# A change to a kernel

A Trainium2 kernel in raw Bass for eight cores. Each change is traced through the code before it is run; then its result is given, and at the end why.

## The inputs

From the reference program:

~~~python
D_MODEL = 1024
BATCH = 8
SEQ = 4096
DEPTH = 1
CHUNK = 64
SUB = 16
N_SUB = CHUNK // SUB
HG_DK = 128
HG_HEADS = D_MODEL // HG_DK
HG_DV = D_MODEL // HG_HEADS
HG_WIDTH = HG_HEADS * HG_DK
HG_VWIDTH = HG_HEADS * HG_DV
CONV_WIDTH = D_MODEL
CONV_TAPS = 31
FFN_HIDDEN = -(-8 * D_MODEL // (3 * 256)) * 256
DEEPNORM_ALPHA = (2 * DEPTH) ** 0.25
DEEPNORM_BETA = (8 * DEPTH) ** -0.25
LN_EPS = 1e-5
IN_WIDTH = 2 * HG_WIDTH + 2 * HG_VWIDTH + 2 * CONV_WIDTH + 2 * D_MODEL
IN_SPLITS = [HG_WIDTH,
             2 * HG_WIDTH,
             2 * HG_WIDTH + HG_VWIDTH,
             2 * HG_WIDTH + 2 * HG_VWIDTH,
             2 * HG_WIDTH + 2 * HG_VWIDTH + CONV_WIDTH,
             2 * HG_WIDTH + 2 * HG_VWIDTH + 2 * CONV_WIDTH,
             2 * HG_WIDTH + 2 * HG_VWIDTH + 2 * CONV_WIDTH + D_MODEL]
kernel_name = "hgrn2_conformer_conv_gated_hybrid"
def setup_inputs(seed: int = 0) -> dict:
    key = jax.random.key(seed)
    ks = jax.random.split(key, 20)
    f32 = jnp.float32
    def nrm(k, shape, scale):
        return jax.random.normal(k, shape, f32) * scale
    return {
        "x": jax.random.normal(ks[0], (BATCH, SEQ, D_MODEL), f32),
        "w_in": nrm(ks[1], (DEPTH, D_MODEL, IN_WIDTH), D_MODEL ** -0.5),
        "lb_param": nrm(ks[2], (DEPTH + 1, HG_WIDTH), 0.1),
        "hg_norm_g": 1.0 + nrm(ks[3], (DEPTH, HG_DV), 0.01),
        "w_hg_out": nrm(ks[4], (DEPTH, HG_VWIDTH, D_MODEL), HG_VWIDTH ** -0.5),
        "conv_w": nrm(ks[5], (DEPTH, CONV_TAPS, CONV_WIDTH), CONV_TAPS ** -0.5),
        "conv_b": nrm(ks[6], (DEPTH, CONV_WIDTH), 0.01),
        "conv_ln_g": 1.0 + nrm(ks[7], (DEPTH, CONV_WIDTH), 0.01),
        "conv_ln_b": nrm(ks[8], (DEPTH, CONV_WIDTH), 0.01),
        "w_conv_out": nrm(ks[9], (DEPTH, CONV_WIDTH, D_MODEL), CONV_WIDTH ** -0.5),
        "w_out": nrm(ks[10], (DEPTH, D_MODEL, D_MODEL), D_MODEL ** -0.5 * DEEPNORM_BETA),
        "ln1_g": 1.0 + nrm(ks[11], (DEPTH, D_MODEL), 0.01),
        "ln1_b": nrm(ks[12], (DEPTH, D_MODEL), 0.01),
        "w_ffn_in": nrm(ks[13], (DEPTH, D_MODEL, 2 * FFN_HIDDEN), D_MODEL ** -0.5),
        "w_ffn_out": nrm(ks[14], (DEPTH, FFN_HIDDEN, D_MODEL), FFN_HIDDEN ** -0.5 * DEEPNORM_BETA),
        "ln2_g": 1.0 + nrm(ks[15], (DEPTH, D_MODEL), 0.01),
        "ln2_b": nrm(ks[16], (DEPTH, D_MODEL), 0.01),
    }
~~~

## The kernel

This version passes the check below. Parts that the changes do not touch are left out, as marked.

~~~python
import numpy as np
from contextlib import ExitStack
import concourse.bass as bass
import concourse.mybir as mybir
from concourse.bass_utils import run_bass_kernel_spmd
F32 = mybir.dt.float32
BF16 = mybir.dt.bfloat16
AF = mybir.ActivationFunctionType
ALU = mybir.AluOpType
D = 1024
NH = 8
FFN = 2816
# ... lines 13 to 19 left out
TS = 512
NT = SEQ // TS
NB = SEQ // 128
NSTEP = 4 * NT
TW = 158
CG = 16
UW = 33
PAGE = 128
NW1 = 12
# ... lines 29 to 35 stand in the diff
         (("P1", 0), ("P3", 2), ("P7", 0), ("P5", 1), ("P2", 0), ("P6", 0), ("P4", 0)) if n >= back]
F1SEQ += [("P3", NPB - 2), ("P5", NPB - 1), ("P3", NPB - 1)]
RAWAT = {"P1": 0, "P2": 1, "P4": 2}
# ... lines 39 to 45 stand in the diff
CSTEPS = NSTEP - 4
def conv_plan():
    units = []
# ... lines 49 to 89 left out
class Sbuf:
# ... lines 91 to 95 left out
    def at(self, name, off, shape, dt):
        nb = 4 if dt == F32 else 2
# ... lines 98 to 104 left out
def build_nc():
    nc = bass.Bass("TRN2", target_bir_lowering=False)
    def din(name, shape):
        return nc.dram_tensor(name, shape, F32, kind="ExternalInput").ap()
# ... lines 109 to 120 left out
    ws_d = nc.dram_tensor("ws", [128, (NWS + KH) * 512], BF16).ap()
    xtb_d = nc.dram_tensor("xtb", [NT, 128, 8, TS], BF16).ap()
# ... lines 123 to 127 left out
    A = Sbuf(nc)
    es = ExitStack()
    with es:
# ... lines 131 to 146 left out
        slots = [A.at(f"W{i}", wo + i * 8192, [128, 8, 512], BF16) for i in range(5)]
        ro = take(65536)
        xT = A.at("xT", ro, [128, NT, 8, TS], BF16)
# ... lines 150 to 176 left out
        def sub(start, end):
            c = [start]
            def f(name, shape, dt):
                nb = 4 if dt == F32 else 2
# ... lines 181 to 191 left out
        lnt = inR("lnt", [128, 4, D], F32)
# ... lines 193 to 226 left out
        def sem(name):
            return es.enter_context(nc.semaphore(name))
        p_f, p_q, p_t, p_a, p_og, p_k, p_o, p_v, p_m = [sem("p_" + n) for n in ("f", "q", "t", "a", "og", "k", "o", "v", "m")]
        p_g, p_c = sem("p_glu"), sem("p_conv")
        a_x0, a_f, a_q, a_og, a_ln, a_sq, a_v, a_e3, a_e2, a_m1, a_m2 = [
            sem("a_" + n) for n in ("x0", "f", "q", "og", "ln", "sq", "v", "e3", "e2", "m1", "m2")]
        a_sg, a_y, a_lb = sem("a_sg"), sem("a_y"), sem("a_lb")
        d_one, d_w8, d_w0, d_w1, d_x1, d_x2, d_cst, d_lb, d_z, d_smk = [
            sem("d_" + n) for n in ("one", "w8", "w0", "w1", "x1", "x2", "cst", "lb", "z", "smk")]
        d_kt, d_am, d_u, d_sc, d_ot, d_qp, d_k3, d_kb, d_q2, d_on = [
            sem("d_" + n) for n in ("kt", "am", "u", "sc", "ot", "qp", "k3", "kb", "q2", "on")]
        d_gu, d_y, d_u0, d_mk = sem("d_glu"), sem("d_y"), sem("d_u0"), sem("d_mask")
        o_e, o_r = sem("o_e"), sem("o_r")
        m_xw = [sem(f"m_xw{k}") for k in range(8)]
        m_s0 = [sem(f"m_s0{k}") for k in range(4)]
        m_s1 = [sem(f"m_s1{k}") for k in range(4)]
        m_sx1 = [sem(f"m_sx1{k}") for k in range(2)]
        m_sx2 = [sem(f"m_sx2{k}") for k in range(2)]
        m_pp, m_id, m_tab, m_lnt = sem("m_pp"), sem("m_id"), sem("m_tab"), sem("m_lnt")
        m_x = {t: sem(f"m_x{t}") for t in range(3, NT)}
        m_w1 = [sem(f"m_w1{k}") for k in range(5)]
        m_T = [sem(f"m_T{k}") for k in range(2)]
        m_y = [sem(f"m_y{k}") for k in range(3)]
        m_os = sem("m_os")
        m_cw = [sem("m_cw0"), sem("m_cw1")]
# ... lines 252 to 261 left out
        SECT = [("ma", 0), ("mb", 0), ("op", 0), ("m", 1), ("f1", 0)]
        for i in range(1, NT):
            SECT += [("op", i), ("f2", i - 1)] + ([("m", i + 1)] if i + 1 < NT else []) + [("f1", i)]
        SECT += [("f2", NT - 1)]
        def branches(what, j):
            return {"ma": (0,), "mb": (1,), "m": (1, 0) if j < 7 else (0, 1)}[what]
        def rows2(i):
            return (2, 3, 0, 1) if i else (0, 1, 2, 3)
        PUSE, PLIST, PBANK, PBEFORE, last_in = {}, [], {}, {}, {}
        emptied_by = {"a": 0, "d": 0}
        NMA = 18
        ring, f1ring = [0], {}
        def plan_bank(key, who, at=None):
            emptied_by[who] += 1
            n = len(PLIST)
            PUSE[key] = (n, who, emptied_by[who])
            PLIST.append(key)
            if n < NMA:
                b = 6 + n % 2
            else:
                b = (ring[0] if at is None else at) % 8
                ring[0] += at is None
            PBANK[key], PBEFORE[key] = b, last_in.get(b)
            last_in[b] = key
        for sc in SECT:
            i = sc[1]
            if sc[0] in ("ma", "mb", "m"):
                for j in range(8):
# ... lines 290 to 296 stand in the diff
                        plan_bank(("ht", i - 1, j - 3), "d")
            elif sc[0] == "op":
                for tb in range(4):
                    for nb in range(2):
                        plan_bank(("op", i, tb, nb), "d")
# ... lines 302 to 312 left out
            elif sc[0] == "f1":
                for jj in range(NFF):
                    plan_bank(("fg", i, jj), "a")
                    plan_bank(("fu", i, jj), "d")
                    if jj == 13 and i + 2 < NT:
                        plan_bank(("c1", i + 2), "a")
                        plan_bank(("c2", i + 2), "d")
            elif i == 0:
                for nb in range(2):
                    for tb in range(4):
                        plan_bank(("f2", i, tb, nb), "d")
            else:
                r = ring[0]
                ring[0] += 8
                for P in WPROD:
                    for q in range(2):
# ... lines 329 to 335 stand in the diff
            return PUSE[key][0] + 1
        def emptied(key):
# ... lines 338 to 345 left out
        WSEQ, WFINAL = [], []
        for sc in SECT:
# ... lines 348 to 357 left out
            elif sc[0] == "f1":
                for n in range(NPB):
                    WSEQ += [(sc, 10 + n), (sc, 200 + n)]
                    P, k = SUMSEQ[4 * n + 3]
                    WFINAL += [("1P4", i, n), ("1" + P, i, k)]
            elif i == 0:
                WSEQ += [(sc, b) for b in range(21, 27)]
                WFINAL += [("f2", i, 3, k // 3) for k in range(6)]
            else:
# ... lines 367 to 377 stand in the diff
        SLAT, MLAT = {}, {}
        for i in range(1, NT):
# ... lines 380 to 388 left out
        RAWROWS = {"B11": WPROD.index("P1") * KH, "B21": WPROD.index("P2") * KH, "B22": WPROD.index("P3") * KH, "B12": NWS}
        RAWPARTS = {}
        for k in range(2):
            up, low = RAWROWS[("B11", "B12")[k]], RAWROWS[("B21", "B22")[k]]
            RAWPARTS[21 + 3 * k] = [(0, up, 8)]
            RAWPARTS[22 + 3 * k] = [(0, up + 8, 3), (3, low, 5)]
# ... lines 395 to 401 stand in the diff
        a_p2, d_p2 = sem("a_p2"), sem("d_p2")
        LNSEQ = [("l1", 0, tb) for tb in range(4)]
        for i in range(1, NT):
            LNSEQ += [("l1", i, tb) for tb in range(4)] + [("l2", i - 1, tb) for tb in rows2(i - 1)]
# ... lines 406 to 412 stand in the diff
        d_mx, d_st, d_ln, d_cs, d_cn, d_s1, d_s2, d_b = [
            sem("d_" + n) for n in ("mx", "st", "ln", "cs", "cn", "s1", "s2", "b")]
        d_m2, d_r, d_se = sem("d_m2"), sem("d_r"), sem("d_se")
        o_e0, o_pw, o_nb, o_g, o_b, o_s1, o_s2 = [sem("o_" + n) for n in ("e0", "pw", "nb", "g", "b", "s1", "s2")]
        m_on, m_xT2 = sem("m_on"), sem("m_xT2")
        m_R = [sem(f"m_R{k}") for k in range(2)]
        m_cp = [sem(f"m_cp{k}") for k in range(4)]
        m_o = [sem(f"m_o{k}") for k in range(2)]
        def h_of(i):
            return xT2 if i == NT - 1 else hT
        def hidden_done(e, i):
# ... lines 424 to 426 left out
            else:
                e.wait_ge(p_p2, filled(("1P3", i, NPB - 1)))
                e.wait_ge(*emptied(("1P3", i, NPB - 1)))
# ... lines 430 to 432 left out
        def x_here(e, t):
            if t == 0:
                e.wait_ge(a_x0, 8)
            elif t < 3:
                e.wait_ge((d_x1, d_x2)[t - 1], 2)
            else:
                e.wait_ge(m_x[t], 32)
# ... lines 440 to 451 left out
        def tensor_program(e):
# ... lines 453 to 456 left out
            def c_units(units):
                for u in units:
# ... lines 459 to 462 left out
                    if kind == "g":
                        q, blk = divmod(n, NB)
                        W = slots[SLOT1[8 + q]]
# ... lines 466 to 477 left out
                    else:
# ... lines 479 to 483 left out
                        for gr in range(4):
                            for tail in range(2):
                                for j in range(4):
                                    cl, ti = g * CG + gr * 4 + j, (gr * 4 + j) * TW
                                    inst = e.matmul(
                                        ps[32 * j:32 * j + NB, gr * 128:gr * 128 + (30 if tail else 128)],
                                        lhsT=u_[:, cl // 4, (0 if tail else 1):(0 if tail else 1) + NB, cl % 4],
# ... lines 491 to 499 stand in the diff
                    inst.then_inc(p_p2, 1)
            def w_here(n):
                e.wait_ge(*WARRIVE[n])
                return slots[WSLOT[n]]
            def pair_product(i, P, n):
                key, h = ("1" + P, i, n), h_of(i)
                if P in RAWAT:
                    W = quarter(w_here(WIDX[("f1", i), 10 + n]), RAWAT[P])
                else:
                    g = SUMAT[P, n]
                    W = quarter(w_here(WIDX[("f1", i), 200 + g // 4]), g % 4)
# ... lines 511 to 513 left out
                else:
                    m = {"P5": 0, "P6": 1, "P7": 2, "P4": 3}[P]
                    e.wait_ge(d_ht, 4 * (i - 1) + {"P7": 1, "P5": 2, "P6": 3, "P4": 4}[P])
# ... lines 517 to 533 left out
            def conv_sums(i):
                pa, pb = pbank(("c1", i)), pbank(("c2", i))
                e.wait_ge(*before(("c1", i)))
# ... lines 537 to 544 left out
                    e.matmul(pa, lhsT=ones1024[:], rhs=scb[0][:], start=True, stop=True).then_inc(p_p2, 1)
                    e.matmul(pb, lhsT=ones1024[:], rhs=scb[1][:], start=True, stop=True).then_inc(p_p2, 1)
            def tail(s, k):
# ... lines 548 to 554 stand in the diff
            for _ in range(NWARM):
                e.matmul(pst[:, 3584:3712], lhsT=ones128[:], rhs=ones128[:], start=True, stop=True)
            for kc in range(8):
# ... lines 558 to 671 left out
            for sc in SECT[1:]:
                i = sc[1]
                if sc[0] in ("mb", "m"):
                    for j in range(8):
                        n = WIDX[sc, j]
                        W = w_here(n)
# ... lines 678 to 691 stand in the diff
                            conv_sums(1)
                elif sc[0] == "op":
                    e.wait_ge(d_mx, 8 * (i + 1))
                    Ws = [w_here(WIDX[sc, b]) for b in (8, 9)]
                    for tb in range(4):
                        for nb in range(2):
# ... lines 698 to 703 left out
                elif sc[0] == "f1" and i > 0:
                    for tb in range(4):
                        e.wait_ge(*emptied(("ht", i, tb)))
# ... lines 707 to 710 left out
                elif sc[0] == "f1":
                    halves = True
                    for jj in range(NFF):
                        if jj % 2 == 0:
                            W = w_here(WIDX[sc, 10 + jj // 2])
# ... lines 716 to 722 left out
                        for t0, t1 in ((0, 256), (256, 512)) if jj == 0 and halves else ((0, 512),):
                            if jj == 0:
                                for tb in range(t0 // 128, t1 // 128):
                                    e.wait_ge(*emptied(("ht", i, tb)))
# ... lines 727 to 734 left out
                elif i == 0:
                    for nb in range(2):
                        Ws = [w_here(WIDX[sc, 21 + 3 * nb + g]) for g in range(3)]
                        for tb in range(4):
                            key = ("f2", i, tb, nb)
                            e.wait_ge(*before(key))
                            hidden_done(e, 0)
                            chain(pbank(key), [(actb[:, kc, tb * 128:(tb + 1) * 128], Ws[kc // 8][:, kc % 8, :])
                                               for kc in range(NFF)]).then_inc(p_p2, 1)
                else:
                    for m, P in enumerate(WPROD):
                        for g in range(m * KH // 8, ((m + 1) * KH - 1) // 8 + 1):
                            w_here(WIDX[sc, 100 + g])
                        for q in range(2):
                            key = (P, i, q)
                            e.wait_ge(*before(key))
                            if P == "P1":
                                e.wait_ge(d_ml, MLAT["C22", i, KH // 2])
                                e.wait_ge(*emptied(("1P3", i, KH // 2)))
                            elif P in ("P4", "P2"):
                                hidden_done(e, i)
                            else:
                                e.wait_ge(d_sw, 4 * (i - 1) + {"P6": 2, "P7": 3, "P5": 1, "P3": 4}[P])
                            for kc in range(KH):
                                r = m * KH + kc
                                W = slots[WSLOT[WIDX[sc, 100 + r // 8]]]
# ... lines 761 to 771 left out
        def scalar_program(e):
# ... lines 773 to 795 left out
            def conv_mean(i):
                e.wait_ge(p_p2, filled(("c1", i)))
                if i >= 2:
                    e.wait_ge(d_b, 2 * (i - 1))
                e.activation(out=cmean[:], in_=pbank(("c1", i)), func=AF.Copy).then_inc(a_p2, 1)
# ... lines 801 to 810 left out
            def rows_bf16(i, tb):
                n = 4 * i + tb
                e.wait_ge(d_ln, 2 * n + 2)
                if n >= 2:
                    e.wait_ge(p_p2, filled(("ht", (n - 2) // 4, (n - 2) % 4)))
                e.activation(out=hb[n % 2][:], in_=Rb[i % 2][:, tb, :], func=AF.Copy).then_inc(a_hb, 1)
            def copy_bank(P, i, n):
# ... lines 818 to 822 left out
                elif n >= 1:
                    e.wait_ge(d_ml, MLAT["C11" if P == "P1" else "C21", i, n - 1])
# ... lines 825 to 832 left out
            def gate_psum(i, n):
                e.wait_ge(p_p2, filled(("1P3", i, n)))
                if n >= 1:
                    e.wait_ge(*emptied(("1P3", i, n - 1)))
                e.activation(out=gate12[:], in_=pbank(("1P3", i, n))[:, 0:256], func=AF.Silu).then_inc(a_sl, 1)
            def rows_scaled(i, tb):
                r = Rb[i % 2][:, tb, :]
                e.wait_ge(o_nb, L2AT[i, tb] + 1)
                e.activation(out=r, in_=r, func=AF.Identity, scale=stt_[tb][:, 15:16],
                             bias=stt_[tb][:, 16:17]).then_inc(a_ni, 1)
# ... lines 843 to 849 left out
            for kc in range(8):
                e.wait_ge(m_xw[kc], 16)
                e.activation(out=xT[:, 0, kc, :], in_=stg01[:, kc, 0:512], func=AF.Copy).then_inc(a_x0, 1)
# ... lines 853 to 1021 left out
        def vector_program(e):
            def c_units(units):
                for kind, n in units:
# ... lines 1025 to 1039 left out
                    elif n % 2 == 1:
# ... lines 1041 to 1043 left out
                        e.tensor_scalar(out=yst[n % 3][:, :, ::-1], in0=ps.rearrange("p (a b) -> p a b", a=4), scalar1=0.5,
                                        scalar2=None, op0=ALU.mult, op1=ALU.bypass).then_inc(d_y, 1)
            def conv_shift(i, j):
                e.wait_ge(m_cp[j // 2], 16 * (i + 1))
                e.tensor_scalar(out=conv_scratch(i, 0, j), in0=cpre[:, j, :], scalar1=cb[:, j:j + 1], scalar2=None,
                                op0=ALU.add, op1=ALU.bypass).then_inc(d_cs, 1)
            def conv_var(i):
                m2, var = (scr[4], scr[5]) if i else (scr[0], scr[1])
                e.wait_ge(*emptied(("c1", i)))
                e.tensor_tensor(out=m2[:], in0=cmean[:], in1=cmean[:], op=ALU.mult).then_inc(d_m2, 1)
# ... lines 1054 to 1062 left out
            def row_sums(i):
# ... lines 1064 to 1067 left out
                for tb in range(4):
                    e.wait_ge(*emptied(("ht", i, tb)))
# ... lines 1070 to 1074 left out
            def pair_sums(n):
                k = WIDX[("f1", 0), 10 + n]
                W = slots[WSLOT[k]][:].rearrange("p a b -> p (a b)")
# ... lines 1078 to 1089 left out
            def add_bank(P, i, n):
# ... lines 1091 to 1094 left out
                e.tensor_tensor(out=c[:], in0=c[:], in1=pbank(key), op=ALU.add).then_inc(d_p2, 1)
            def hidden_sum(C, i, n):
# ... lines 1097 to 1099 left out
                e.tensor_tensor(out=actb[:, j, t:t + 256], in0=c[:, 0:256], in1=c[:, 256:512], op=ALU.mult).then_inc(d_ml, 1)
            def hidden_psum(i, n):
                e.wait_ge(a_sl, SLAT["C12", i, n])
                e.tensor_tensor(out=actb[:, 2 * n, 256:512], in0=gate12[:], in1=pbank(("1P3", i, n))[:, 256:512],
                                op=ALU.mult).then_inc(d_p2, 1)
            def conv_norm(i, j):
                e.wait_ge(a_c, 2 * i + 2)
                e.wait_ge(a_cq, 8 * i + 8)
                e.scalar_tensor_tensor(out=cpre[:, j, :], in0=cpre[:, j, :], scalar=cb[:, j:j + 1], in1=cmean[:],
                                       op0=ALU.add, op1=ALU.subtract).then_inc(d_cn, 1)
                e.wait_ge(d_cn, 2 * (8 * i + j) + 1)
                e.tensor_tensor(out=cpre[:, j, :], in0=cpre[:, j, :], in1=crstd[:], op=ALU.mult).then_inc(d_cn, 1)
            def row_stats(what, i, tb):
                n, st, R = LNAT[what, i, tb], stt_[tb], Rb[i % 2]
                if (what, i) == ("l2", NT - 1):
                    e.wait_ge(d_se, 4)
                    e.bn_stats(out=st[:, 6:12], in_=R[:, tb, 512:1024]).then_inc(d_st, 2)
                else:
                    for q in range(2):
                        e.bn_stats(out=st[:, q * 6:q * 6 + 6], in_=R[:, tb, q * 512:(q + 1) * 512]).then_inc(d_st, 1)
                e.wait_ge(d_st, 4 * n - 2)
                e.bn_aggr(out=st[:, 12:14], in_=st[:, 0:12]).then_inc(d_st, 1)
                e.wait_ge(d_st, 4 * n - 1)
                e.tensor_scalar(out=st[:, 14:15], in0=st[:, 13:14], scalar1=(4.0 if what == "l1" else 1.0) * LN_EPS,
                                scalar2=None, op0=ALU.add, op1=ALU.bypass).then_inc(d_st, 1)
            def row_norm(i, tb):
                n, st, r = LNAT["l1", i, tb], stt_[tb], Rb[i % 2][:, tb, :]
                e.wait_ge(m_lnt, 16)
                e.scalar_tensor_tensor(out=r, in0=r, scalar=st[:, 12:13], in1=lnt[:, 0, :], op0=ALU.subtract,
                                       op1=ALU.mult).then_inc(d_ln, 1)
                e.wait_ge(d_ln, 2 * (4 * i + tb) + 1)
                e.wait_ge(o_pw, n)
                e.scalar_tensor_tensor(out=r, in0=r, scalar=st[:, 15:16], in1=lnt[:, 1, :], op0=ALU.mult,
                                       op1=ALU.add).then_inc(d_ln, 1)
            def rows_centred(tb):
                r = Rb[1][:, tb, :]
                e.wait_ge(d_st, 4 * LNAT["l2", NT - 1, tb])
                e.scalar_tensor_tensor(out=r, in0=r, scalar=stt_[tb][:, 12:13], in1=lnt[:, 2, :], op0=ALU.subtract,
                                       op1=ALU.mult).then_inc(d_r, 1)
            def rows_spread(tb, c):
                r = Rb[1][:, tb, c]
                e.wait_ge(o_pw, LNAT["l2", NT - 1, tb])
                e.scalar_tensor_tensor(out=r, in0=r, scalar=stt_[tb][:, 15:16], in1=lnt[:, 3, c], op0=ALU.mult,
                                       op1=ALU.add).then_inc(d_r, 1)
# ... lines 1144 to 1155 left out
            def weight_sum(k):
                T3, T1, T2 = Tsum
                if k == 0:
                    for b in range(21, 27):
                        e.wait_ge(*WARRIVE[WIDX[("f2", 0), b]])
# ... lines 1161 to 1171 left out
                else:
                    e.wait_ge(d_tw, 3)
                    e.wait_ge(p_p2, filled(("f2", 0, 3, 0)))
# ... lines 1175 to 1190 left out
            def part_out(P, i, q):
                key, R = (P, i, q), Rb[i % 2]
# ... lines 1193 to 1218 left out
            def tail(s, k):
                what, j = TAIL.get((s, k), ("", 0))
                if what == "m":
                    e.wait_ge(*emptied(("mg", 0, j, 0)))
                    e.wait_ge(p_p2, filled(("my", 0, j, 0)))
                    e.scalar_tensor_tensor(out=part[:, j, :], in0=part[:, j, :], scalar=1.0, in1=pbank(("my", 0, j, 0)),
                                           op0=ALU.add, op1=ALU.mult).then_inc(d_p2, 1)
# ... lines 1226 to 1373 left out
            for sc in SECT[1:]:
                i = sc[1]
                if sc[0] in ("mb", "m"):
                    for j in range(8):
                        order = branches(sc[0], j)
                        terms = []
                        for k, c in enumerate(order):
# ... lines 1381 to 1383 left out
                            e.scalar_tensor_tensor(out=scr[n % 4][:], in0=scr[n % 4][:], scalar=1.0, in1=pbank(("my", i, j, c)),
                                                   op0=ALU.add, op1=ALU.mult).then_inc(d_p2, 1)
# ... lines 1386 to 1391 left out
                        e.tensor_tensor(out=mixed[:, j, :], in0=terms[0], in1=terms[1], op=ALU.add).then_inc(d_mx, 1)
# ... lines 1393 to 1401 left out
                elif sc[0] == "op":
# ... lines 1403 to 1405 left out
                    R = Rb[i % 2]
                    e.wait_ge(m_R[i % 2], 64 * (i // 2 + 1))
                    for tb in range(4):
                        for nb in range(2):
                            key, r = ("op", i, tb, nb), R[:, tb, nb * 512:(nb + 1) * 512]
                            e.wait_ge(p_p2, filled(key))
                            e.scalar_tensor_tensor(out=r, in0=r, scalar=2.0 * ALPHA, in1=pbank(key), op0=ALU.mult,
                                                   op1=ALU.add).then_inc(d_p2, 1)
# ... lines 1414 to 1444 left out
                elif sc[0] == "f1":
                    nxt = i + 2
                    for jj in range(NFF):
                        e.wait_ge(*emptied(("fg", i, jj)))
                        e.wait_ge(p_p2, filled(("fu", i, jj)))
                        e.tensor_tensor(out=actb[:, jj, :], in0=scr[jj % 3][:], in1=pbank(("fu", i, jj)),
                                        op=ALU.mult).then_inc(d_p2, 1)
# ... lines 1452 to 1462 left out
                else:
                    R = Rb[i % 2]
                    if i == 0:
                        weight_sum(0)
                        weight_sum(1)
                        for nb in range(2):
                            for tb in range(4):
                                key, r = ("f2", i, tb, nb), R[:, tb, nb * 512:(nb + 1) * 512]
                                e.wait_ge(p_p2, filled(key))
                                e.wait_ge(d_ln, 2 * tb + 2)
                                e.wait_ge(a_hb, tb + 1)
                                e.scalar_tensor_tensor(out=r, in0=r, scalar=ALPHA, in1=pbank(key), op0=ALU.mult,
# ... lines 1475 to 1484 stand in the diff
                    else:
                        act_sums(i, (0, 1))
                        for P in WPROD:
                            for q in range(2):
                                part_out(P, i, q)
                                if P == "P1" and q == 1:
                                    act_sums(i, (2,))
                                if P == "P4" and q == 1:
                                    act_sums(i, (3,))
                                if i < NT - 1 and P in ("P2", "P6"):
                                    row_norm(i + 1, q + 2 * (P == "P6"))
                                if i == NT - 2 and P in ("P5", "P3"):
                                    rows_back(NT - 1, q + 2 * (P == "P3"))
                                if i == NT - 1 and P in ("P2", "P7"):
                                    tb = q + 2 * (P == "P7")
                                    e.wait_ge(*emptied((P, i, q)))
                                    e.bn_stats(out=stt_[tb][:, 0:6], in_=R[:, tb, 0:512]).then_inc(d_se, 1)
                                if P in ("P5", "P3"):
                                    e.wait_ge(*emptied((P, i, q)))
                                    row_stats("l2", i, q + 2 * (P == "P5"))
# ... lines 1505 to 1522 stand in the diff
                    if b in (2, 9):
                        e.wait_ge(d_w0, 4)
# ... lines 1525 to 1540 left out
            def row_shift(i, tb):
                st = stt_[tb]
                e.wait_ge(o_pw, LNAT["l2", i, tb])
                e.tensor_scalar(out=st[:, 16:17], in0=st[:, 12:13], scalar1=st[:, 15:16], scalar2=-1.0, op0=ALU.mult,
                                op1=ALU.mult).then_inc(o_nb, 1)
            def row_scale(i, tb, c):
                n, r = L2AT[i, tb] + 1, Rb[i % 2][:, tb, c]
                e.wait_ge(a_ni, n)
                e.tensor_tensor(out=r, in0=r, in1=lnt[:, 2, c], op=ALU.mult).then_inc(o_g, 1)
            def row_offset(i, tb, c):
                n, r = L2AT[i, tb] + 1, Rb[i % 2][:, tb, c]
                e.wait_ge(o_g, n)
                e.tensor_tensor(out=r, in0=r, in1=lnt[:, 3, c], op=ALU.add).then_inc(o_b, 1)
# ... lines 1554 to 1557 left out
            for s in range(NSTEP):
                t = s % NT
                glus = sum(u[0] == "g" for u in CUNITS[:len(LEAD) + sum(len(h[w]) for h in CPLAN[:s] for w in h)])
                while xq and 4 + 2 * (10 - len(xq)) < glus:
# ... lines 1562 to 1567 left out
                    e.dma_start(out=xT[:, t_, 4 * k:4 * k + 4, :], in_=xt_d[t_, :, 4 * k:4 * k + 4, :]).then_inc(m_x[t_], 16)
                if s >= 1:
                    e.wait_ge(a_f, s + 1)
                    for _ in range(2):
                        if w1q and (s // NT, glus // NB) >= (0, 0) and \
                                s >= {10: 8, 4: 8, 11: 16, 6: 16}.get(w1q[0][0], 0) and \
                                glus >= {3: 32, 5: 64, 7: 96}.get(w1q[0][0], 0):
# ... lines 1575 to 1581 stand in the diff
                            e.dma_start(out=w2b_d[b, :, k * 2048:(k + 1) * 2048],
                                        in_=w2_d[b, :, k * 2048:(k + 1) * 2048]).then_inc(m_cw[b >= 9], 16)
                        else:
                            h = KH * 256
                            to = list(RAWROWS.values())[b - NCAST] * 512 + k * h
                            of = (b - NCAST) * 2 * h + k * h
                            e.dma_start(out=ws_d[:, to:to + h], in_=w2f_d[:, of:of + h]).then_inc(m_cf, 16)
# ... lines 1589 to 1609 left out
                e.tensor_tensor(out=r[:, :, 0:8:2], in0=E[:, :, 0:8:2], in1=E[:, :, 1:8:2], op=ALU.mult).then_inc(o_r, 1)
                cast(1)
            for sc in SECT[2:]:
# ... lines 1613 to 1620 left out
                elif sc[0] == "f2":
                    whole = slice(0, D)
                    if i == NT - 1:
# ... lines 1624 to 1635 stand in the diff
                            row_shift(i, tb)
                            row_scale(i, tb, whole)
                            row_offset(i, tb, whole)
        def sync_program(e):
            def load_w(n):
                sc, b = WSEQ[n]
                if b >= 100:
                    load_parts(n)
                    return
                c0, c1 = (0, 4096)
                if sc[0] == "f1" and sc[1]:
                    c1 = 3072
                elif sc[0] == "ma":
                    c1 = 2048
                elif sc[0] == "mb":
                    c0 = 2048
                if WPRIOR[n] is not None:
                    slot_free(n)
                if b >= 21:
                    e.wait_ge(m_cf, 16 * 8)
                    for at, row, rows in RAWPARTS[b]:
                        e.dma_start(out=slots[WSLOT[n]][:, at:at + rows, :].rearrange("p a b -> p (a b)"),
# ... lines 1658 to 1664 stand in the diff
                if WSEQ[WPRIOR[n]][0] == ("f2", 0):
                    if WSEQ[WPRIOR[n]][1] in (22, 23):
                        e.wait_ge(m_wt, 32)
                    else:
                        e.wait_ge(d_tw, 3)
                if WSEQ[WPRIOR[n]][0] == ("f1", 0):
                    e.wait_ge(d_fs, 4 * (WSEQ[WPRIOR[n]][1] - 9))
            def load_parts(n):
                w = slots[WSLOT[n]][:].rearrange("p a b -> p (a b)")
                slot_free(n)
                if WSEQ[n][1] >= 200:
                    g = WSEQ[n][1] - 200
                    for k in range(2):
                        e.wait_ge(m_fs[k], 64 * (6 - k))
                    e.dma_start(out=w, in_=wf_d[:, g * 4096:(g + 1) * 4096]).then_inc(m_w[WSLOT[n]], 16)
                else:
                    g = WSEQ[n][1] - 100
                    cols = min(8, NWS - 8 * g) * 512
                    e.wait_ge(m_wt, 32)
                    e.wait_ge(m_wu, 48)
                    e.dma_start(out=w[:, 0:cols], in_=ws_d[:, g * 4096:g * 4096 + cols]).then_inc(m_w[WSLOT[n]], 16)
            def store_pair_sums(n):
                for q, P in enumerate(("P5", "P6", "P7", "P3")):
                    if q == 0:
                        e.wait_ge(d_fs, 4 * n + 4)
                    g = SUMAT[P, n]
                    e.dma_start(out=wf_d[:, g * 1024:(g + 1) * 1024], in_=Fst[n % 2][:, q]).then_inc(m_fs[n % 2], 16)
            def store_sums():
                for k, P in enumerate(("P7", "P5", "P6")):
                    r = WPROD.index(P) * KH
# ... lines 1695 to 1697 left out
            def store_in_place():
                e.wait_ge(d_tw, 4)
                for b, a, z, P, r in SUMROWS:
                    r += WPROD.index(P) * KH
                    e.dma_start(out=ws_d[:, r * 512:(r + z - a) * 512],
                                in_=slots[WSLOT[WIDX[("f2", 0), b]]][:, a:z, :].rearrange("p a b -> p (a b)")).then_inc(m_wt, 16)
# ... lines 1704 to 1713 left out
            def load_x(i):
                e.wait_ge(m_xs, 16 * (NT - 1))
                e.dma_start(out=xT2[:], in_=xtb_d[i]).then_inc(m_xT2, 16)
# ... lines 1717 to 1732 left out
            def store_rows(i, tb):
                e.wait_ge(o_b, L2AT[i, tb] + 1)
# ... lines 1735 to 1755 left out
            for s in range(NSTEP + 1):
# ... lines 1757 to 1763 left out
                if s == NSTEP - 4:
                    e.wait_ge(p_g, 4 * NB)
                    load_w(1)
                    e.wait_ge(p_v, NSTEP - 4)
                    load_on(0)
                c_units(CPLAN[s]["f"])
# ... lines 1770 to 1778 stand in the diff
                        load_cpre(0, q)
                for w in ("og", "k", "k2", "v"):
                    c_units(CPLAN[s][w])
                for k in range(3):
                    what, j = TAIL.get((s, k), ("", 0))
                    if what == "m" and j < 6:
                        load_w(j + 2)
                if s == NSTEP - 2:
                    load_w(8)
                    load_w(9)
                if s == NSTEP - 1:
                    load_on(1)
                    e.wait_ge(p_v, NSTEP - 1)
                    for tb in range(4):
# ... lines 1793 to 1800 stand in the diff
                load_cpre(1, q)
            for n0, (sc, b) in enumerate(WSEQ):
# ... lines 1803 to 1812 left out
                if sc == ("op", 0) and b == 8:
                    e.wait_ge(d_mx, 8)
                    e.dma_start(out=lnt[:].rearrange("p a b -> p (a b)"), in_=lnp_d).then_inc(m_lnt, 16)
# ... lines 1816 to 1824 left out
                if sc[0] == "f1":
                    if i == 0:
                        store_pair_sums(b - 10)
                    if b in (11, 13, 15, 17) and 1 <= i < NT - 1:
                        e.wait_ge(m_o[(i - 1) % 2], 64 * ((i - 1) // 2 + 1))
# ... lines 1830 to 1832 left out
                if sc[0] == "op" and b == 8 and 1 <= i < NT - 1:
                    if i == 1:
                        e.wait_ge(m_fs[0], 64 * 6)
                    else:
                        e.wait_ge(p_p2, filled(("1P5", i - 1, NPB - 1)))
# ... lines 1838 to 1845 left out
                if sc[0] == "m" and i >= 2 and i + 1 < NT and b == 1:
                    if i == 2:
                        e.wait_ge(m_wu, 48)
                    else:
                        e.wait_ge(p_p2, filled(("P3", i - 2, 1)))
                    for q in range(4):
                        load_cpre(i + 1, q)
                if sc[0] == "m" and i >= 2 and b in (4, 5, 6, 7):
                    store_rows(i - 2, rows2(i - 2)[b - 4])
# ... lines 1855 to 1867 stand in the diff
            return W[:].rearrange("p a b -> p (a b)")[:, k * 1024:(k + 1) * 1024].rearrange("p (a x c) -> p a x c", a=4, x=2)
        def squares_added(i, n):
# ... lines 1870 to 1872 left out
        def conv_add(e, s1, s2, i, j):
# ... lines 1874 to 1881 left out
            e.tensor_tensor(out=cmean[:], in0=cpre[:, 0, :] if j == 1 else cmean[:], in1=cpre[:, j, :],
                            op=ALU.add).then_inc(s1, 1)
# ... lines 1884 to 1886 left out
            e.tensor_tensor(out=crstd[:], in0=scr[3][:] if j == 1 else crstd[:], in1=scr[3 + j % 3][:],
                            op=ALU.add).then_inc(s2, 1)
# ... lines 1889 to 1924 left out
        w2.append(np.concatenate([h.reshape(8, 128, 256).transpose(1, 0, 2).reshape(128, 2048) for h in halves], axis=1))
    for nb in range(2):
# ... lines 1927 to 1930 left out
        w2.append(np.concatenate([q.transpose(2, 0, 1, 3).reshape(128, 1024) for q in quarters], axis=1))
# ... lines 1932 to 1962 left out
~~~

## The check

Each version is built for the chip and then run in the instruction-level simulator with its race detector on. The run must end, and the outputs must be finite and agree with the reference within bounds. A version can fail by a data race, a semaphore race, a deadlock, NaN or inf, wrong values, a read of memory that it has not written, or a refusal by the build. The simulator fills memory that was never written with NaN and refuses most reads of bytes that still belong to an earlier tile. The race detector takes semaphore waits and drains, with what follows from them, as order. Queue order serves between TensorE's matmuls and transposes, except in the row-tile case below; on another engine it does not order a compute instruction's write after an earlier compute instruction's read, whatever the distance. It also counts as data races, when nothing orders them, two engines on one PSUM bank and 32-partition quadrant, reads included; two matmuls from different row tiles of one tiling mode into one bank and quadrant; and two Pool instructions in which different Q7 cores both read or both write the same 16 partitions, the cores being counted from each operand's start partition. A wait on an engine's compute instruction covers its earlier compute instructions. Most reads of SBUF or PSUM bytes last written under another tensor's name are refused, padding included.

## Change 1, to the kernel above

~~~diff
--- before.py
+++ after.py
@@ -29,7 +29,7 @@
 NWARM = 40
 NW2 = 21
 KH = NFF // 2
-WPROD = ("P1", "P4", "P2", "P6", "P7", "P5", "P3")
+WPROD = ("P1", "P4", "P6", "P7", "P5", "P2", "P3")
 NWS = len(WPROD) * KH
 NPB = NFF // 2
 F1SEQ = [(P, n - back) for n in range(NPB) for P, back in
@@ -39,7 +39,7 @@
 SUMSEQ = [k for k in F1SEQ if k[0] not in RAWAT]
 SUMAT = {k: n for n, k in enumerate(SUMSEQ)}
 NCAST = 21
-NCASTS = NCAST + 4
+CASTS_BY = [max(0, min(NCAST, (s - 4) * NCAST // 20)) + max(0, min(4, s - 27)) for s in range(NSTEP + 1)]
 PP_N = 52
 TAB_N = 128 * 1266
 SLOT1 = {0: 0, 1: 1, 8: 4, 2: 2, 9: 3, 3: 4, 4: 0, 10: 1, 5: 3, 6: 2, 11: 4, 7: 1}
@@ -290,7 +290,7 @@
                     for c in branches(sc[0], j):
                         plan_bank(("mg", i, j, c), "a")
                         plan_bank(("my", i, j, c), "d")
-                    if (sc[0], j) in (("ma", 1), ("mb", 6)):
+                    if (sc[0], j) in (("ma", 2), ("mb", 6)):
                         plan_bank(("c1", int(sc[0] == "mb")), "a")
                         plan_bank(("c2", int(sc[0] == "mb")), "d")
                     if sc[0] == "m" and 3 <= j < 7:
@@ -329,7 +329,7 @@
                         plan_bank((P, i, q), "d", r + {"P4": 0, "P2": 2, "P7": 6}.get(P, 4) + q)
                         if i == NT - 2 and P in ("P5", "P3"):
                             tb = q + 2 * (P == "P3")
-                            plan_bank(("ht", NT - 1, tb), "d", r + 2 + q)
+                            plan_bank(("ht", NT - 1, tb), "d", r + (0 if P == "P5" else 2) + q)
         def pbank(key):
             return bank(PBANK[key])
         def filled(key):
@@ -367,11 +367,13 @@
                 WSEQ += [(sc, 100 + g) for g in range((NWS + 7) // 8)]
                 WFINAL += [(WPROD[min(8 * g + 7, NWS - 1) // KH], i, 1) for g in range((NWS + 7) // 8)]
         WIDX = {w: n for n, w in enumerate(WSEQ)}
-        WSLOT = ([0, 4] * 4 + [0, 4, 2, 1] * 2 + [5, 6, 2, 1, 0, 4] * 64)[:len(WSEQ)]
+        WSLOT = ([0, 4] * 4 + [0, 4, 2, 1, 2, 1, 0, 4] + [5, 6, 2, 1, 0, 4] * 64)[:len(WSEQ)]
+        WLOW = (12, 13)
         WPRIOR = [max((k for k in range(8 if 8 <= n < 16 else 0, n) if WSLOT[k] == WSLOT[n]), default=None)
-                  for n in range(len(WSEQ))]
+                  if n not in WLOW else None for n in range(len(WSEQ))]
         m_w = {i: sem(f"m_w{i}") for i in (0, 1, 2, 4, 5, 6)}
         m_wh = {i: sem(f"m_wh{i}") for i in (0, 4)}
+        m_wl = {i: sem(f"m_wl{i}") for i in (2, 1)}
         m_wt, m_wu, m_cf, m_xs = [sem(n) for n in ("m_wt", "m_wu", "m_cf", "m_xs")]
         d_tw, d_sw, d_ht, d_fs, d_ml, a_sl = [sem(n) for n in ("d_tw", "d_sw", "d_ht", "d_fs", "d_ml", "a_sl")]
         m_fs = [sem(f"m_fs{k}") for k in range(2)]
@@ -395,7 +397,7 @@
             RAWPARTS[23 + 3 * k] = [(0, low + 5, 6)]
         WARRIVE, come = {}, {}
         for n in range(len(WSEQ)):
-            way = (m_wh if 8 <= n < 16 and WSLOT[n] in m_wh else m_w)[WSLOT[n]]
+            way = (m_wl if n in WLOW else m_wh if 8 <= n < 16 and WSLOT[n] in m_wh else m_w)[WSLOT[n]]
             come[way.name] = come.get(way.name, 0) + 16 * len(RAWPARTS.get(WSEQ[n][1], (0,)))
             WARRIVE[n] = way, come[way.name]
         p_p2 = sem("p_p2")
@@ -406,7 +408,7 @@
         LNSEQ += [("l2", NT - 1, tb) for tb in rows2(NT - 1)]
         L2AT = {(i, tb): 4 * i + n for i in range(NT) for n, tb in enumerate(rows2(i))}
         LNAT = {k: n + 1 for n, k in enumerate(LNSEQ)}
-        TAIL = {(NSTEP - 3, 0): ("m", 0), (NSTEP - 3, 1): ("m", 1), (NSTEP - 2, 0): ("c", 0), (NSTEP - 2, 1): ("m", 2),
+        TAIL = {(NSTEP - 3, 0): ("m", 0), (NSTEP - 3, 1): ("m", 1), (NSTEP - 2, 0): ("m", 2), (NSTEP - 2, 1): ("c", 0),
                 (NSTEP - 1, 0): ("m", 3), (NSTEP - 1, 1): ("m", 4), (NSTEP, 0): ("m", 5), (NSTEP, 1): ("m", 6),
                 (NSTEP, 2): ("m", 7)}
         a_hb, a_ni, a_cq, a_c, a_un = [sem("a_" + n) for n in ("hb", "ni", "cq", "c", "un")]
@@ -491,9 +493,9 @@
                                         rhs=T[:, ti + 128:ti + 158] if tail else T[:, ti:ti + 128],
                                         start=not tail, stop=bool(tail))
                         inst.then_inc(p_c, 1)
-            def merge_group(i, j, c, W):
+            def merge_group(i, j, c, W, half):
                 x_, o_, u_ = (xT2, on2, un) if i else (xT[:, 0], on0, un)
-                Wh = W[:].rearrange("p a b -> p (a b)")[:, c * 2048:(c + 1) * 2048].rearrange("p (a b) -> p a b", b=256)
+                Wh = W[:].rearrange("p a b -> p (a b)")[:, half * 2048:(half + 1) * 2048].rearrange("p (a b) -> p a b", b=256)
                 for key, cols, src in ((("mg", i, j, c), 0, x_), (("my", i, j, c), 128, (o_, u_)[c])):
                     e.wait_ge(*before(key))
                     inst = chain(pbank(key), [(Wh[:, kc, cols:cols + 128], src[:, kc, :]) for kc in range(8)])
@@ -548,7 +550,7 @@
                 what, j = TAIL.get((s, k), ("", 0))
                 if what == "m":
                     e.wait_ge(m_on, 16)
-                    merge_group(0, j, 0, w_here(WIDX[("ma", 0), j]))
+                    merge_group(0, j, 0, w_here(WIDX[("ma", 0), j]), 0)
                 elif what == "c":
                     conv_sums(0)
             e.wait_ge(d_one, 1)
@@ -678,14 +680,14 @@
                         if sc[0] == "mb":
                             if j == 0:
                                 e.wait_ge(a_un, 8)
-                            merge_group(0, j, 1, W)
+                            merge_group(0, j, 1, W, int(n not in WLOW))
                         else:
                             if j == 0:
                                 e.wait_ge(a_un, 8 * (i + 1))
                                 e.wait_ge(m_xT2, 16 * i)
                                 e.wait_ge(m_on, 16 * (i + 1))
                             for c in branches("m", j):
-                                merge_group(i, j, c, W)
+                                merge_group(i, j, c, W, c)
                             if 3 <= j < 7:
                                 transpose_rows(i - 1, j - 3)
                         if sc[0] == "mb" and j == 6:
@@ -1475,10 +1477,10 @@
                                                        op1=ALU.add).then_inc(d_p2, 1)
                                 if nb == 0 and tb == 0:
                                     weight_sum(2)
-                                if (nb, tb) in ((0, 1), (0, 2), (1, 0), (1, 1)):
-                                    row_norm(1, 2 * nb + tb - (not nb))
                                 if nb == 0 and tb == 3:
                                     weight_sum(3)
+                                if nb == 1:
+                                    row_norm(1, tb)
                                 if nb == 1:
                                     e.wait_ge(*emptied(key))
                                     row_stats("l2", i, tb)
@@ -1505,18 +1507,12 @@
                                 if i == NT - 1 and (P, q) == ("P3", 0):
                                     rows_centred(0)
                     if sc == ("f2", NT - 1):
-                        r3 = R[:, 3, :]
                         e.wait_ge(d_r, 1)
                         rows_spread(0, slice(0, D))
                         rows_centred(1)
                         e.wait_ge(d_r, 3)
                         for h in range(2):
                             rows_spread(1, slice(h * 512, h * 512 + 512))
-                        c = slice(512, D)
-                        e.wait_ge(a_ni, L2AT[i, 3] + 1)
-                        e.tensor_tensor(out=r3[:, c], in0=r3[:, c], in1=lnt[:, 2, c], op=ALU.mult).then_inc(d_r, 1)
-                        e.wait_ge(d_r, 6)
-                        e.tensor_tensor(out=r3[:, c], in0=r3[:, c], in1=lnt[:, 3, c], op=ALU.add).then_inc(d_r, 1)
         def gpsimd_program(e):
             def w1_chunk(b, k):
                 if k == 0:
@@ -1575,7 +1571,7 @@
                             w1_chunk(*w1q.pop(0))
                 if s == 1:
                     e.dma_start(out=tabb_d, in_=tab_d).then_inc(m_tab, 16)
-                ca, cz = [max(0, min(NCASTS, (k * NCASTS) // (NSTEP - 11))) for k in (s - 2, s - 1)]
+                ca, cz = [CASTS_BY[s], CASTS_BY[s + 1]]
                 def cast(k):
                     for b in range(ca, cz):
                         if b < NCAST:
@@ -1624,12 +1620,10 @@
                         for tb in (2, 3):
                             row_rstd("l2", i, tb)
                             row_shift(i, tb)
-                        row_scale(i, 2, whole)
+                            row_scale(i, tb, whole)
+                            row_offset(i, tb, whole)
                         row_rstd("l2", i, 0)
                         row_rstd("l2", i, 1)
-                        row_offset(i, 2, whole)
-                        row_scale(i, 3, slice(0, 512))
-                        row_offset(i, 3, slice(0, 512))
                     else:
                         for tb in rows2(i):
                             row_rstd("l2", i, tb)
@@ -1658,7 +1652,8 @@
                                     in_=ws_d[:, row * 512:(row + rows) * 512]).then_inc(m_w[WSLOT[n]], 16)
                     return
                 e.wait_ge(m_cw[b >= 9], 16 * (18 if b < 9 else 24))
-                e.dma_start(out=slots[WSLOT[n]][:].rearrange("p a b -> p (a b)")[:, c0:c1],
+                at = 2048 if n in WLOW else 0
+                e.dma_start(out=slots[WSLOT[n]][:].rearrange("p a b -> p (a b)")[:, c0 - at:c1 - at],
                             in_=w2b_d[b, :, c0:c1]).then_inc(WARRIVE[n][0], 16)
             def slot_free(n):
                 e.wait_ge(p_p2, filled(WFINAL[WPRIOR[n]]))
@@ -1770,9 +1765,9 @@
                 c_units(CPLAN[s]["q"])
                 if s >= 2:
                     store_on(s - 2)
-                if 8 <= s < 7 + NT:
-                    x_here(e, s - 7)
-                    e.dma_start(out=xtb_d[s - 7], in_=xT[:, s - 7]).then_inc(m_xs, 16)
+                if 18 <= s < 17 + NT:
+                    x_here(e, s - 17)
+                    e.dma_start(out=xtb_d[s - 17], in_=xT[:, s - 17]).then_inc(m_xs, 16)
                 if s == NSTEP - 4:
                     e.wait_ge(p_c, 4 * CG)
                     for q in range(4):
@@ -1793,8 +1788,10 @@
                         load_R(0, tb)
                     e.wait_ge(p_q, NSTEP)
                     load_w(10)
+                    load_w(12)
                     e.wait_ge(p_v, NSTEP)
                     load_w(11)
+                    load_w(13)
             store_on(NSTEP - 1)
             for q in range(4):
                 e.wait_ge(a_un, 2 * q + 2)
@@ -1855,13 +1852,13 @@
                 for n in range(n0 + 1, len(WSEQ)):
                     if WPRIOR[n] == n0:
                         load_w(n)
-            for tb, c0, c1, way, n in ((0, 0, D, d_r, 2), (2, 0, D, o_b, L2AT[NT - 1, 2] + 1), (1, 0, 512, d_r, 4),
-                                       (1, 512, D, d_r, 5), (3, 0, 512, o_b, L2AT[NT - 1, 3] + 1), (3, 512, D, d_r, 7)):
+            for tb, c0, c1, way, n in ((2, 0, D, o_b, L2AT[NT - 1, 2] + 1), (3, 0, D, o_b, L2AT[NT - 1, 3] + 1),
+                                       (0, 0, D, d_r, 2), (1, 0, 512, d_r, 4), (1, 512, D, d_r, 5)):
                 row = (NT - 1) * TS + tb * 128
                 e.wait_ge(way, n)
                 e.dma_start(out=out_d[row:row + 128, c0:c1], in_=Rb[1][:, tb, c0:c1]).then_inc(m_o[1], 16)
             for k in range(2):
-                e.wait_ge(m_o[k], 64 * (NT // 2) + 32 * k)
+                e.wait_ge(m_o[k], 64 * (NT // 2) + 16 * k)
         def snap_of(P, n):
             return {"P1": snap[0], "P6": snap[1]}[P] if P != "P7" else snap[2 + n % 2]
         def quarter(W, k):
~~~

### Trace

1. The hunks, in order.
 - `WPROD` is reordered from P1,P4,P2,P6,P7,P5,P3 to P1,P4,P6,P7,P5,P2,P3.
 - `CASTS_BY` replaces the linear cast schedule.
 - The conv sums 0 are planned after ("ma", 2), and `TAIL` swaps ("c", 0) with ("m", 2).
 - The ("ht", NT-1, tb) banks for P5 become r+0+q.
 - `WSLOT` for n = 8..15 becomes 0,4,2,1,2,1,0,4. `WLOW` = (12, 13) gets new semaphores `m_wl`, a `WPRIOR` of None and the lower slot halves.
 - `merge_group` takes a `half`.
 - The f2 section of tile 0 calls `row_norm(1, tb)` for all tb at nb == 1.
 - The last tile's row 3 work moves wholly to Pool, and the output stores are reordered.
 - The xtb stores move to s = 18..24.
 - `load_w(12)` and `load_w(13)` are called explicitly.
 - The final `m_o` wait drops from +32 to +16.

2. `CASTS_BY`. With NSTEP = 32 the list has 33 entries, indices 0..32. Values: s = 4 gives 0, s = 5 gives 1, s = 14 gives 10, s = 24 gives 21. Indices 28 to 32 give 22, 23, 24, 25, 25. So b runs over 0..24 once each: nine blocks below 9 give 18 increments of 16, and twelve give 24. Both match the waits `16 * (18 if b < 9 else 24)`. The four `m_cf` blocks give 8 DMAs, matching `16 * 8`. Counts close.

3. The conv sums 0. New plan order: mg/my for j = 0, 1, 2 take n = 0..5, and c1/c2 take 6 and 7. `TAIL` gives m0 and m1 at s = 29, then m2 and c0 at s = 30. All the engines that show a tail read the same `TAIL`, so `PUSE` counts and issue order agree. The total up to m7 is 16 + 2 = 18 = `NMA`. It closes.

4. `WLOW`. Is half a slot read before it arrives, or overwritten? n = 10 loads slot 2 columns 2048:4096 (`c0 = 2048`), while n = 12 loads the same slot at `c0 - at` = 0 up to 2048. The two are disjoint. `merge_group(0, j, 1, W, int(n not in WLOW))` takes half 0 for n = 12, 13 and half 1 otherwise. `WARRIVE[12]` = (`m_wl[2]`, 16), apart from `m_w[2]`. `load_w(12)` follows `wait_ge(p_q, NSTEP)` and `load_w(13)` follows `wait_ge(p_v, NSTEP)`, as their upper-half partners do. n = 14 finds prior 8 and n = 15 finds prior 9. n = 18 (slot 2) finds prior 12, whose final product comes after n = 10's on PE. The Trainium skill's tensor engine page says matmuls start and complete in program order, so one wait covers both. It closes.

5. `row_norm(1, tb)` in f2 of tile 0. It runs tb = 0, 1, 2, 3. Its inner wait is `d_ln >= 2 * (4 * i + tb) + 1`: 9, 11, 13, 15. Before it, tile 0's four calls leave `d_ln` = 8, so each first instruction reaches exactly the value. Increasing tb keeps this sound.

6. `WPROD` and `act_sums`. PE waits on `d_sw`: P6 needs 2, P7 needs 3, P5 needs 1, P3 needs 4. Vector produces sums 0 and 1 first, sum 2 after P1, sum 3 after P4. In the new order P6 finds 2, P7 finds 3, and P3 comes last. No cycle there.

7. `WPROD` and `row_norm`. The vector loop for 1 ≤ i < NT-1 reads: `if i < NT - 1 and P in ("P2", "P6"): row_norm(i + 1, q + 2 * (P == "P6"))`. Under the old order P2 came first, so tb ran 0, 1, then 2, 3 at P6. Under the new order P6 is third and P2 sixth, so tb runs 2, 3, 0, 1. Does the counter tolerate that?
 - i = 1, P6, q = 0 calls `row_norm(2, 2)`. `d_ln` stands at 16: tiles 0 and 1, four calls each, two increments a call.
 - This agrees with the old order, where `row_norm(2, 0)` waited for 2*8 + 1 = 17 right after its first instruction.
 - The first `scalar_tensor_tensor` raises `d_ln` to 17.
 - Then `e.wait_ge(d_ln, 2 * (4 * i + tb) + 1)` asks for 2 * (8 + 2) + 1 = 21.
 - The missing increments are those of `row_norm(2, 0)` and `row_norm(2, 1)`, which stand later on the same vector queue, at P2.
 
 Could another engine raise `d_ln`? Every printed increment is in `row_norm`, and the old count leaves no room for extra ones: with them, the exact waits of 17 to 23 would no longer guard the first instruction of each pair. The vector engine stops here for ever.

8. What follows from that stop. Vector never drains P7's and P5's banks, PE stalls on `before(...)`, scalar waits on `d_ln` in `rows_bf16`, and the sync engine waits on products not filled. Nothing frees the vector queue.

9. The same reorder in the last tile. `row_stats` begins with `e.wait_ge(d_se, 4)` for ("l2", NT-1). `d_se` is raised by `bn_stats` at P2 and P7, two each. New order: P7 gives 2, then P5 q = 0 calls `row_stats("l2", 7, 2)`, which wants 4, while P2's two come after P5 on the same queue. This is a second, independent stop of the same kind, later in the run.

10. The ("ht", NT-1) banks. At i = NT-2, P5 now uses r+0+q, last used by P4, and P3 uses r+2+q, last used by P2. `before` is derived from `last_in`, so it follows the plan. The PE lines that issue these transposes are left out.

11. The tail. Pool's rows 2 and 3 use `row_scale` and `row_offset` in the order tb = 2, 3, so `o_g` and `o_b` counts match `L2AT` + 1. Vector's `d_r` reaches 1, 2, 3, 4, 5, matching stores at 2, 4, 5. The last tile issues 5 DMAs of 16, so `m_o[1]` needs 192 + 80 = 272 = 256 + 16. It closes.

12. The xtb stores at s = 18..24 cover t = 1..7 once, seven increments, matching `16 * (NT - 1)`. Whether later overwrites of `xT` wait for `m_xs` stands in lines left out, so a race here stays only possible.

13. Weighing: steps 7 and 9 are certain on every schedule, the first already in the second section of tile 1. No race is shown before it. The forecast is a deadlock, with the vector engine waiting for `d_ln` 21 at 17.

Verdict before the run: it deadlocks (chance of passing: 3 in 100).

### Result

The version deadlocked.

~~~text
DeadlockException: Deadlock detected!
simulate(): machine quiescent with 5 timeline(s) still parked — deadlock:
  Core 0: DVE waits for an instruction of its own.
  Core 0: DVE is stuck at I-27477 (EventSemaphore, just before kernel.py:1134): d_ln (Sem225) is 17 and must be >= 21. DVE I-27479 (TensorScalarPtr, kernel.py:1134) would add 1, but comes 2 instructions after this wait, on the same engine; 46 more instructions would add to it.
  Core 0: ACT is stuck at I-22349 (EventSemaphore, just before kernel.py:818): d_ln (Sem225) is 17 and must be >= 18. DVE I-27479 (TensorScalarPtr, kernel.py:1134) would add 1, but comes 2 instructions after I-27477, where DVE is stuck; 46 more instructions would add to it.
  Core 0: SP is stuck at I-32148 (EventSemaphore, just before kernel.py:1656): p_p2 (Sem215) is 274 and must be >= 275. PE I-11890 (Matmult, kernel.py:768) would add 1, but comes 12 instructions after I-11878, where PE is stuck; 782 more instructions would add to it.
  Core 0: PL is stuck at I-30887 (EventSemaphore, just before kernel.py:1536): d_st (Sem224) is 64 and must be >= 68. DVE I-27504 (BNStats, kernel.py:1121) would add 1, but comes 27 instructions after I-27477, where DVE is stuck; 187 more instructions would add to it.
  Core 0: PE is stuck at I-11878 (EventSemaphore, just before kernel.py:768): d_p2 (Sem217) is 163 and must be >= 164. DVE I-27482 (TensorTensor, kernel.py:1204) would add 1, but comes 5 instructions after I-27477, where DVE is stuck; 504 more instructions would add to it.
~~~

## Trying a fix

Steps 7 and 9: `row_norm(2, 2)` waits for `d_ln` 21 at 17, and `row_stats` would want `d_se` 4 at 2. Norms must run 0 to 3 before P5's `row_stats` rewrites `stt_[2]`, so at P6 and P7, not P2; rows 2 and 3 need `d_se` 2.

~~~diff
--- before.py
+++ after.py
@@ -1115,5 +1115,5 @@
                 n, st, R = LNAT[what, i, tb], stt_[tb], Rb[i % 2]
                 if (what, i) == ("l2", NT - 1):
-                    e.wait_ge(d_se, 4)
+                    e.wait_ge(d_se, 2 if tb >= 2 else 4)
                     e.bn_stats(out=st[:, 6:12], in_=R[:, tb, 512:1024]).then_inc(d_st, 2)
                 else:
@@ -1494,6 +1494,6 @@
                                 if P == "P4" and q == 1:
                                     act_sums(i, (3,))
-                                if i < NT - 1 and P in ("P2", "P6"):
-                                    row_norm(i + 1, q + 2 * (P == "P6"))
+                                if i < NT - 1 and P in ("P6", "P7"):
+                                    row_norm(i + 1, q + 2 * (P == "P7"))
                                 if i == NT - 2 and P in ("P5", "P3"):
                                     rows_back(NT - 1, q + 2 * (P == "P3"))
~~~

P6 and P7 hold the third and fourth places that P2 and P6 held, so `d_ln` rises in row order and every norm precedes the statistics that reuse its `stt_` tile. In the last tile P7 supplies `d_se` 2 before P5, and P2 supplies 4 before P3. No count changes. The risk is in left-out lines: `part_out`, `act_sums`, and overwrites of `xT` after the later xtb stores may still hide a fault. Chance of passing: 80 in 100.

The patched version passed the check.

The run confirms that the patched version ends without a reported fault, though it was not run on a chip. The patch cures both stops with the new `WPROD` kept, and gives up no part of the change. The two hunks were tested only together, so neither is proven alone. "No count changes" holds for increments; the `d_se` threshold for rows 2 and 3 falls from 4 to 2. The printed code shows no other place to mend.

## Why change 1 failed

The deciding rule is in the code: `2 * (4 * i + tb) + 1` codes the row into the threshold, so the calls must come in ascending `tb`. Before the change "P2" stood ahead of "P6" in `WPROD`, and with `q + 2 * (P == "P6")` that gave this order.

For `d_se` the rule is that, of the increments on its own queue, a wait may count only those issued earlier. Every printed increment of `d_se` is on the vector queue. Both "P2" and "P7" used to precede "P5".

A chip would hang as well, since the engine's queue is in order and the increments sit behind the wait.

The trace in hindsight. The forecast was right, by the true cause, and step 7 decided it.

One false statement, in step 13: "already in the second section of tile 1". In `SECT` tile 1 has m, op, f1, f2, so the stop is in its fourth.

On step 8, the message gives the count: PE wants `d_p2` 164, which DVE I-27482 would add. That is likely the drain of P6, q = 1, needed before P5, q = 1.

Step 9's second stop is real by the code, but no run showed it alone. The patched version removes it with `2 if tb >= 2 else 4`.

Step 7 does not say that the norms must also precede P5. There `row_stats` rewrites `st[:, 12:13]`, one of the two scalars that `row_norm` reads from the row's `stt_` tile, so ascending order alone would not have been enough.

Steps 10 and 12 rested partly on left-out lines. The patched version keeps those banks and stores, and the check reported no fault in either.

To carry over. When a list that drives a loop is reordered, recompute every wait whose threshold assumes the old order, whether it is coded from the item's index or fixed, as `d_se` 4 was. Check that each increment it needs from its own queue is issued earlier there, and that none it needs from another engine depends on something behind the wait. Check also that values kept in shared tiles are still read before the loop rewrites them.
